# A change to a kernel

A Trainium2 kernel in raw Bass. Each change is traced through the code before it is run; then its result is given, and at the end why.

## The inputs

From the reference program:

~~~python
D_MODEL = 1024
BATCH = 1
SEQ = 256
DEPTH = 2
N_A = DEPTH // 2
PLE_DIM = 256
NORM_EPS = 1e-6
L2_EPS = 1e-6
GDN_QK_HEADS = 8
GDN_V_HEADS = 16
GDN_HEAD_DIM = 128
GDN_CONV = 4
GDN_CHUNK = 64
GDN_QK_W = GDN_QK_HEADS * GDN_HEAD_DIM
GDN_V_W = GDN_V_HEADS * GDN_HEAD_DIM
GDN_CONV_W = 2 * GDN_QK_W + GDN_V_W
GDN_IN_W = GDN_CONV_W + GDN_V_W + 2 * GDN_V_HEADS
NSA_HEADS = 16
NSA_GROUPS = 4
NSA_HEAD_DIM = 64
NSA_REP = NSA_HEADS // NSA_GROUPS
CMP_BLOCK = 32
CMP_STRIDE = 16
CMP_HIDDEN = 256
SEL_BLOCK = 64
SEL_TOPK = 16
WINDOW = 512
Q_BLOCK = 128
FORCED_SCORE = 1e4
NSA_Q_W = NSA_HEADS * NSA_HEAD_DIM
NSA_QG_W = NSA_Q_W + 3 * NSA_HEADS
NSA_KV_W = 6 * NSA_GROUPS * NSA_HEAD_DIM
FFN_HIDDEN = ((8 * D_MODEL + 3 * 256 - 1) // (3 * 256)) * 256
kernel_name = "yoco_gdn_nsa_hybrid"
_drawn_inputs = setup_inputs
def setup_inputs(seed: int = 0) -> dict:
    key = jax.random.key(seed)
    ks = jax.random.split(key, 24)
    f32 = jnp.float32
    n_b = DEPTH - N_A
    def nrm(k, shape, fan_in):
        return jax.random.normal(k, shape, f32) * (fan_in ** -0.5)
    def gain(k, shape):
        return 1.0 + 0.05 * jax.random.normal(k, shape, f32)
    dt = jnp.exp(jax.random.uniform(ks[10], (N_A, GDN_V_HEADS), f32, math.log(1e-3), math.log(1e-1)))
    return {
        "x": jax.random.normal(ks[0], (BATCH, SEQ, D_MODEL), f32),
        "p": jax.random.normal(ks[1], (DEPTH, BATCH, SEQ, PLE_DIM), f32),
        "mix_pre_norm": gain(ks[2], (DEPTH, D_MODEL)),
        "mix_post_norm": gain(ks[3], (DEPTH, D_MODEL)),
        "ffn_pre_norm": gain(ks[4], (DEPTH, D_MODEL)),
        "ffn_post_norm": gain(ks[5], (DEPTH, D_MODEL)),
        "gdn_w_in": nrm(ks[6], (N_A, D_MODEL, GDN_IN_W), D_MODEL),
        "gdn_conv_w": nrm(ks[7], (N_A, GDN_CONV, GDN_CONV_W), GDN_CONV),
        "gdn_a_log": jnp.log(jax.random.uniform(ks[8], (N_A, GDN_V_HEADS), f32, 1.0, 16.0)),
        "gdn_dt_bias": dt + jnp.log(-jnp.expm1(-dt)),
        "gdn_o_norm": gain(ks[9], (N_A, GDN_HEAD_DIM)),
        "gdn_w_out": nrm(ks[11], (N_A, GDN_V_W, D_MODEL), GDN_V_W),
        "kv_norm": gain(ks[12], (D_MODEL,)),
        "kv_w": nrm(ks[13], (D_MODEL, NSA_KV_W), D_MODEL),
        "cmp_pos": 0.1 * jax.random.normal(ks[14], (2, CMP_BLOCK, NSA_HEAD_DIM), f32),
        "cmp_w1": nrm(ks[15], (2, CMP_BLOCK * NSA_HEAD_DIM, CMP_HIDDEN), CMP_BLOCK * NSA_HEAD_DIM),
        "cmp_w2": nrm(ks[16], (2, CMP_HIDDEN, NSA_HEAD_DIM), CMP_HIDDEN),
        "nsa_w_qg": nrm(ks[17], (n_b, D_MODEL, NSA_QG_W), D_MODEL),
        "nsa_w_o": nrm(ks[18], (n_b, NSA_Q_W, D_MODEL), NSA_Q_W),
        "ffn_w_in": nrm(ks[19], (DEPTH, D_MODEL, 2 * FFN_HIDDEN), D_MODEL),
        "ffn_w_out": nrm(ks[20], (DEPTH, FFN_HIDDEN, D_MODEL), FFN_HIDDEN),
        "ple_w_in": nrm(ks[21], (DEPTH, PLE_DIM, D_MODEL), PLE_DIM),
        "ple_w_gate": nrm(ks[22], (DEPTH, D_MODEL, D_MODEL), D_MODEL),
    }
def setup_inputs(seed=0):
    import zlib
    import numpy as np
    out = dict(_drawn_inputs(seed))
    spreads = {}
    factors = {}
    for name, (base, spread) in spreads.items():
        noise = np.random.default_rng([zlib.crc32(name.encode()), seed]).standard_normal(out[name].shape)
        drawn = base * np.exp(spread * noise) if base else spread * noise
        out[name] = __import__('jax').numpy.asarray(drawn.astype(out[name].dtype))
    for name, factor in factors.items():
        out[name] = (out[name] * factor).astype(out[name].dtype)
    return out
~~~

## The kernel

This version passes the check below. Parts that the changes do not touch are left out, as marked.

~~~python
from contextlib import ExitStack
import concourse.bass as bass
from concourse import mybir
P = 128
T = 256
TT = T // P
DM = 1024
KD = DM // P
HK, HV, HD = 8, 16, 128
CONVW = (2 * HK + HV) * HD
FFN = 2816
KF = FFN // P
NH, NG, ND = 16, 4, 64
NR = NH // NG
# ... lines 15 to 54 left out
def build(nc, x, p, mix_pre_norm, mix_post_norm, ffn_pre_norm, ffn_post_norm, gdn_w_in, gdn_conv_w, gdn_a_log,
          gdn_dt_bias, gdn_o_norm, gdn_w_out, kv_norm, kv_w, cmp_pos, cmp_w1, cmp_w2, nsa_w_qg, nsa_w_o,
          ffn_w_in, ffn_w_out, ple_w_in, ple_w_gate, out):
    with ExitStack() as ctx:
        def sb(name, shape, dt=F32):
            return ctx.enter_context(nc.sbuf_tensor(name, shape, dt))
        def sem(name):
            return ctx.enter_context(nc.semaphore(name))
# ... lines 63 to 84 left out
        ident = sb("ident", [P, P])
# ... lines 86 to 105 left out
        gates = sb("gates", [P, TT, 3 * NH])
# ... lines 107 to 117 left out
        cst = sb("cmp_stats", [P, 3, TT * NH])
# ... lines 119 to 128 left out
                    n *= v
                v = base[:, used[0]:used[0] + n]
                used[0] += n
                assert used[0] <= base.shape[1], used[0]
                names = "abcde"[:len(shape)]
                return v.rearrange(f"p ({' '.join(names)}) -> p {' '.join(names)}", **dict(zip(names, shape))) \
                    if len(shape) > 1 else v
            return take
        ar = views(gdn[:, 8192:])
        rows = ar(P)
        crows = ar(P)
        wba = ar(KD, 2 * HV)
        wgt = ar(KD, 3 * NH)
        ar = views(gdn)
        dA = ar(2, 4, P)
        dQ = ar(2, 4, P)
        eq = ar(4, P)
        gtri = ar(2, 4, P)
        W = ar(2, 4, P)
        TTp = ar(2, 2, P)
        ktok = ar(2, 2, P)
        yb = ar(2, 2, P)
        bv = ar(2, 4, P)
        Ss = ar(4, P)
        vn = ar(2, 4, P)
        osb = ar(2, 4, P)
        zs = ar(TT, 4, P)
        ar = views(scrf)
        osq = ar(4, P)
        Ap = ar(2, 8, 64)
        Wp = ar(2, 2, P)
        acc = views(gdn[:, 10752:])(4, 2, T)
        xn = y
        qkvf = qkvT[:, :, :].rearrange("p a b -> p (a b)")
        pw1 = qkvf.rearrange("p (v c n) -> p v c n", v=2, c=16)
        ar = views(scrf[:, 2048:4096])
        sil = ar(2, TT, T)
        hdn = ar(2, TT, T)
        ar = views(gdn[:, 4096:])
        kdup = ar(2, NG, T)
        vtk = ar(TT, 2, T)
        ckv = ar(2, 2, T)
        ablk = ar(2, 16, 61)
        hid = ar(2, 2, 60)
        vrep = ar(NG, ND)
        cb = ar(2, 2)
# ... lines 175 to 180 stand in the diff
        vz = ar(NG, NR, ND)
        pr0 = ar(2, 2, 2, P)
        pr1 = ar(2, 2, 2, T)
        pts = ar(2, 2, 2, 3, P)
        ps = ctx.enter_context(nc.psum_tensor("ps", [P, 8, 512], F32))
        def bank(b, *shape):
            n = 1
            for v in shape:
                n *= v
            v = ps[:, b, 0:n]
            names = "abcd"[:len(shape)]
            return v.rearrange(f"p ({' '.join(names)}) -> p {' '.join(names)}", **dict(zip(names, shape))) \
                if len(shape) > 1 else v
        def over(ap, axis, n):
            shape = list(ap.shape)
            shape.insert(axis, n)
            return ap.unsqueeze(axis).to_broadcast(shape)
        def gain(col, k):
            return vecs[:, col + k:col + k + 1]
        MIXPRE, MIXPOST, FFNPRE, FFNPOST, KVN, ONORM, POS = (0, 8), (16, 24), (32, 40), (48, 56), 64, 72, 96
        landed = [sem("landed0"), sem("landed1")]
        ring = landed + [sem(f"ring{i}") for i in range(2, RING)]
        S = {}
        for name in ("wt_act wt_dve hi_done lo_done hi_first lo_first unit_done x_in x_in1 w_first vec0_in vec_in small_in gain_in "
                     "cst_pool cst_dve mixg_ps mixg_sb xn_act xn_dve xt_ps h_ready "
                     "h_sq sq_ready root_done rpost_done xhi_done xlo_done vec_ps vec_sb pre_root rcol_done rb_ps rpre_done "
                     "res_ps res_sb ss_b fin_ps tr_ps ht_ps g_ps ple_m kv_ps v_sb kv_sb q_sb tk_ps tk_sb ba_ps ba_dve ba_act "
                     "tap_done conv_dve conv_extra conv_done silu_done l2_sq sum_ps sum_sb sumt_ps l2_dve l2_root cum_ps cum_act cum_dve "
                     "gtri_done kq_ps dA_ps dA_ex dQ_ps dQ_ex eq_ps eq_ex a_sb qk_sb qdec_sb kt_ps ktok_sb vt_ps bv_sb w_init "
                     "y_ps y_sb t_ps t_sb ap_sb wp_sb zq_hi zq_lo hi_half wq_hi mk_dve p0_act mx0_dve z_ps w_upd u_ps vn_sb fv_sb s_ps s_sb ks_ps r1_sb o_ps o_sb o_sq on_dve on_root on_rec ot_sb "
                     "ot_ps ohi_done olo_done zs_sb "
                     "sg_done hid_done fhi_done flo_done pt_ps phi_done plo_done sgm_done "
                     "ablk_act ablk_dve pts_act w1_in hid_ps hb_sb hid_sb kc_ps kc_sb "
                     "gt_ps gt_dve gt_done cs_ps cs_dve cs_act pct_ps pct_sb fx_dve "
                     "sc_ps mx_dve p_act rl_dve pw_dve ptr_ps av_ps ahi alo out_st").split():
            S[name] = sem(name)
        def block_copies(copy, v, done, between=None):
            for par in range(2):
                if par and between:
                    between()
                for e in range(2):
                    src = ckv[64 * e:64 * e + 64, v].rearrange("p t (n c r) -> p c t n r", c=8, r=2)[:, :, :, :, par]
                    dst = ablk[64 * par:64 * par + 64, v, :, 0:60].rearrange("p c (t e n) -> p c t e n", t=2, e=2)
                    for half in range(2):
                        for t in range(2):
                            last = copy(dst[:, 8 * half:8 * half + 8, t, e, :], src[:, :, t, half:half + NC], *cargs(v))
                        last.then_inc(done, 1)
            copy(ablk[:, v, :, 60], vecs[:, POS + 16 * v:POS + 16 * v + 16], *cargs(v)).then_inc(done, 1)
        def cargs(v):
            return (ACT.Copy,) if v == 0 else ()
# ... lines 231 to 271 left out
        def _(sp):
            def halves(q, dst, src, n):
                for e in range(2):
                    part = slice(0, n // 2) if e == 0 else slice(n // 2, n)
# ... lines 276 to 309 left out
            for u in range(1, 2 * PAIRS["qkv"]):
# ... lines 311 to 313 left out
                for part in (slice(0, 4), slice(4, 8)):
# ... lines 315 to 344 left out
        def _(pool):
# ... lines 346 to 369 left out
            sel(ident[:, :], ident[:, :], ALU.not_equal, 1.0, 0, [[-1, P]], 1)
# ... lines 371 to 373 left out
            sel(identb[:, :], ident[:, :], ALU.is_ge, 0.0, 0, [[0, P]], 0)
# ... lines 375 to 388 left out
            for part in range(8):
                pool.wait_ge(S["unit_done"], U0["fin0"] + 2 * part + 2)
                pool.dma_start(pw1[:, part // 4, 4 * (part % 4):4 * (part % 4) + 4, :],
# ... lines 392 to 396 left out
        def _(pe):
            mm = nc.tensor.matmul
            def transpose(o, i):
                return nc.tensor.transpose(o, i, ident[:, :])
            def unit_products(q, b, xh, xl, tile, k, start, stop):
                o, col = bank(b, 2, T)[:, tile, :], k * UW + tile * P
                mm(o, whi[:, q, col:col + P], xh(k), start=start, stop=False, skip_group_check=True)
                mm(o, whi[:, q, col:col + P], xl(k), start=False, stop=False, skip_group_check=True)
                return mm(o, wlo[:, q, col:col + P], xh(k), start=False, stop=stop, skip_group_check=True)
# ... lines 406 to 411 left out
            def token_products(q, n, b, xs, a, kk, k0, first, end):
                hi, lo = xs(k0 + kk, a)
                o, w_h, w_l = bank(b, NW), whi[:, q, kk * NW:(kk + 1) * NW], wlo[:, q, kk * NW:(kk + 1) * NW]
                mm(o, hi, w_h, start=first and kk == 0, stop=False, skip_group_check=True)
                mm(o, hi, w_l, start=False, stop=False, skip_group_check=True)
                return mm(o, lo, w_h, start=False, stop=end and kk == n - 1, skip_group_check=True)
# ... lines 418 to 444 left out
            def token(a):
                return slice(a * P, (a + 1) * P)
# ... lines 447 to 473 left out
            def logit_rows(c0, n, b, hi_k, lo_k):
                o, cols = ps[0:n, b, 0:T], slice(c0, c0 + n)
                for k in range(KD):
                    mm(o, wtok[:, 0, k, cols], hi_k(k), start=k == 0, stop=False)
                    mm(o, wtok[:, 0, k, cols], lo_k(k), start=False, stop=False)
                    last = mm(o, wtok[:, 1, k, cols], hi_k(k), start=False, stop=k == KD - 1)
                last.then_inc(S["tk_ps"], 1)
            def logit_cols(n, b, count, done):
                pe.wait_ge(S["tk_sb"], count)
                for a in range(TT):
                    last = nc.tensor.transpose(bank(b, TT, n)[:, a, :], tkr[0:n, a * P:(a + 1) * P], ident[0:n, 0:n])
# ... lines 485 to 487 left out
            nc.tensor.transpose(bank(0, 16), rows[0:16, :], ident[0:16, 0:16]).then_inc(S["mixg_ps"], 1)
# ... lines 489 to 496 left out
            def rstd_rows(n, b):
                pe.wait_ge(S["rcol_done"], n)
                for a in range(TT):
                    last = mm(bank(b, TT, P)[:, a, :], rcol[:, a:a + 1].to_broadcast([P, P]), ident[:, :], start=True,
                              stop=True)
                last.then_inc(S["rb_ps"], 1)
            def head_sums(u):
                pe.wait_ge(S["l2_sq"], u + 1)
                for tile in range(2):
                    n = 2 * u + tile
                    last = mm(ps[0:16, 0, 0:T], selt[:, 15 - n:31 - n], scr[:, n, :], start=n == 0, stop=n == 15,
                              skip_group_check=True)
# ... lines 509 to 522 left out
            for u in range(1, 2 * PAIRS["qkv"]):
# ... lines 524 to 534 left out
                if u == 11:
                    pe.wait_ge(S["sum_sb"], 1)
                    for a in range(TT):
                        last = nc.tensor.transpose(bank(4, TT, 16)[:, a, :], tkr[0:16, token(a)], ident[0:16, 0:16])
# ... lines 539 to 542 left out
            mm(bank(6, 2, 32)[:, 0, :], tri_le[:, :], gflat, start=True, stop=True)
            mm(bank(6, 2, 32)[:, 1, :], tri_gt[:, :], gflat, start=True, stop=True).then_inc(S["cum_ps"], 1)
            def decay_rows(j, c):
# ... lines 546 to 549 left out
                mm(o, identb[:, :], over(causb[:, :], 1, 4), start=True, stop=False, skip_group_check=True)
                for n in range(4):
                    last = mm(o[:, n, :], gtri[:, c, n, :], tri_gt[:, :], start=False, stop=n == 3, skip_group_check=True)
                last.then_inc(S["dA_ps"], 1)
            def delta(j):
                def keys(c):
# ... lines 556 to 561 left out
                    for i in range(2):
                        k_, q_ = qkvT[:, HK + 2 * j + i, token(c)], qkvT[:, 2 * j + i, token(c)]
                        mm(bank(2 + c, 4, P)[:, i, :], k_, k_, start=True, stop=True)
                        last = mm(bank(2 + c, 4, P)[:, 2 + i, :], k_, q_, start=True, stop=True)
# ... lines 566 to 582 left out
                def y_products(v, c):
# ... lines 584 to 590 left out
                    for n in range(2):
                        pair = slice(2 * n, 2 * n + 2)
                        r = odd(W[:, c, pair, :], b) if v else odd(over(ident[:, :], 1, 2), b)
# ... lines 594 to 597 left out
                        last = mm(bank((4, 0)[c], 2, P)[:, n, :], a_, r, start=True, stop=True)
# ... lines 599 to 606 left out
                def z_products(v, c):
# ... lines 608 to 612 left out
                    for n in range(2):
                        last = mm(bank(2 + c, 2, P)[:, n, :], TTp[:, c, n, :] if v else even0[:, :], yb[:, c, n, :],
# ... lines 615 to 644 left out
                mm(bank(1, 4, P), ones[:, :], gtri[:, 1], start=True, stop=True).then_inc(S["eq_ps"], 1)
# ... lines 646 to 658 left out
                for n in range(4):
                    last = mm(bank(4, 4, P)[:, n, :], W[:, 0, n, :], bv[:, 0, n, :], start=True, stop=True)
# ... lines 661 to 664 left out
                for n in range(4):
                    last = mm(bank(2, 4, P)[:, n, :], ktok[:, 0, n // 2, :], bv[:, 0, n, :], start=True, stop=True)
# ... lines 667 to 670 left out
                for n in range(4):
                    last = mm(bank(4, 4, P)[:, n, :], qkvT[:, HK + 2 * j + n // 2, P:T], Ss[:, n, :], start=True, stop=True)
                last.then_inc(S["ks_ps"], 1)
                for n in range(4):
                    last = mm(bank(1, 4, P)[:, n, :], dQ[:, 0, n, :], vn[:, 0, n, :], start=True, stop=True)
# ... lines 676 to 680 left out
                for n in range(4):
                    last = mm(bank(2, 4, P)[:, n, :], W[:, 1, n, :], bv[:, 1, n, :], start=True, stop=True)
                last.then_inc(S["u_ps"], 1)
                pe.wait_ge(S["qdec_sb"], j + 1)
                for n in range(4):
                    mm(bank(3, 4, P)[:, n, :], eq[:, n, :], Ss[:, n, :], start=n == 0, stop=False, skip_group_check=True)
# ... lines 687 to 689 left out
                for n in range(4):
                    last = mm(bank(3, 4, P)[:, n, :], dQ[:, 1, n, :], vn[:, 1, n, :], start=False, stop=n == 3,
                              skip_group_check=True)
# ... lines 693 to 710 left out
            def ffn_and_ple(layer):
# ... lines 712 to 754 left out
                post_stage(fout_, FOUT_K, ((2, 3), (0, 1)), hidden_tok,
                           lambda k: pe.wait_ge(S["flo_done"], blocks + k // 2 + 1) if k % 2 == 0 else None, after_first)
                def gate_spot(k, a):
                    return bank((2, 0)[a] + k // 4, 4, P)[:, k % 4, :]
                pe.wait_ge(S["plo_done"], layer + 1)
                for u in range(2):
                    pe.wait_ge(S["lo_done"], U0[pin_] + u + 1)
                    for c in range(2):
                        for a in range(TT):
                            o, s, col = bank(4 + 2 * c + a, NW), place(pin_, u), u * DM + c * NW
                            mm(o, phl[:, u, token(a)], whi[:, s, col:col + NW], start=u == 0, stop=False, skip_group_check=True)
                            mm(o, phl[:, u, token(a)], wlo[:, s, col:col + NW], start=False, stop=False, skip_group_check=True)
                            last = mm(o, phl[:, 2 + u, token(a)], whi[:, s, col:col + NW], start=False, stop=u == 1,
                                      skip_group_check=True)
                    last.then_inc(S["unit_done"], 1)
                    turned_rows(u, hb + 4, gate_spot)
                g0 = x0 + 16
                for c in range(2):
                    for u in range(2):
                        pe.wait_ge(S["lo_done"], U0[gate_] + 2 * c + u + 1)
                        if u == 0:
                            pe.wait_ge(S["xlo_done"], g0 + (2, 4)[c])
                        unit_by_token(place(gate_, u), 4, ((2, 3), (0, 1))[c], x_tok, 4 * u, u == 0, u == 1, "g_ps" if u else None,
                                      (lambda k, a: pe.wait_ge(S["xlo_done"], g0 + 2 * a + u + 1)) if c == 0 else None)
                        if layer == 0 and (c, u) == (1, 0):
                            shared_turned(0)
            def shared_turned(c):
                pe.wait_ge(S["h_ready"], 8 + 2 * c + 2)
                for a in range(TT):
                    for k in range(4 * c, 4 * c + 4):
                        last = transpose(bank(4 + 2 * c + k % 2, 2, T)[:, k // 2 - 2 * c, token(a)], h[:, a, k * P:(k + 1) * P])
                last.then_inc(S["ht_ps"], 1)
            ffn_and_ple(0)
            pe.wait_ge(S["lo_done"], U0["kv"] + 1)
            unit_by_token(place("kv", 0), 4, (2, 3), big_tok8, 0, True, False, None,
                          lambda k, a: pe.wait_ge(S["xlo_done"], 28 + k + 1), lambda: shared_turned(1))
            pe.wait_ge(S["lo_done"], U0["kv"] + 2)
            unit_by_token(place("kv", 1), 4, (2, 3), big_tok8, 4, False, True, "kv_ps",
                          lambda k, a: pe.wait_ge(S["xlo_done"], 28 + k + 1))
            rstd_rows(3, 1)
            for u in range(2, 6):
                if u == 3:
                    pe.wait_ge(S["rpre_done"], 2)
                if u > 3:
                    pe.wait_ge(S["v_sb"], u - 3)
                stage_unit("kv", u % 2, bighi, biglo8, u // 2, u - 2)
            pe.wait_ge(S["w1_in"], 128)
# ... lines 802 to 814 stand in the diff
            logit_cols(3 * NH, 7, 2, S["gt_ps"])
            pe.wait_ge(S["hid_sb"], 4)
            for e in range(2):
                last = mm(bank(6, 60), w2k[:, e].rearrange("p d n -> p (d n)"), hid[:, 0, e, :], start=e == 0, stop=e == 1)
            last.then_inc(S["kc_ps"], 1)
            pe.wait_ge(S["gt_dve"], 2)
            for gr in range(NG):
                for e in range(2):
                    last = mm(ps[0:60, 7, gr * ND:(gr + 1) * ND],
                              hrep[:, gr, e, :], w2v[:, e, :], start=e == 0, stop=e == 1)
            last.then_inc(S["kc_ps"], 1)
            def cmp_scores(hf, b):
                for a in range(TT):
                    for m in range(4):
                        last = mm(bank(b, TT, 4, 2 * NC)[:, a, m, :], qT[:, 4 * hf + m, token(a)],
                                  kcz[:, 2 * hf + m // 2].rearrange("p e n -> p (e n)"), start=True, stop=True)
                last.then_inc(S["cs_ps"], 1)
            def cmp_turned(hf, b):
                pe.wait_ge(S["cs_dve"], 9 * hf + 9)
                for gg in range(2):
                    for a in range(TT):
                        last = transpose(bank(b, 2, T)[0:60, gg, token(a)],
                                         cs[:, hf, a, NR * gg:NR * gg + NR, :].rearrange("p h n -> p (h n)"))
                last.then_inc(S["pct_ps"], 1)
            halves = (slice(0, 64), slice(64, 128))
            def scores(p, t):
                g = p // 2
                if p:
                    pe.wait_ge(S["p_act" if t else "p0_act"], 2 * p)
                o = [bank(2 + 2 * e, 2, T) if t else bank(3 + 2 * e, 2, P) for e in range(2)]
                for b in range(2):
                    for e in range(2):
                        mm(o[e][:, b, :], qT[halves[e], p, token(t)], kdup[halves[e], b, g, 0:(t + 1) * P], start=b == 0,
                           stop=False, skip_group_check=True)
                for half in range(2):
                    for e in range(2):
                        last = mm(o[e][:, :, t * P:(t + 1) * P], maskh[halves[e], 0, half, :],
                                  over(maskh[halves[e], 1, half, :], 1, 2), start=False, stop=half == 1, skip_group_check=True)
                        if half:
                            last.then_inc(S["sc_ps"], 1)
            def turned(p, e):
                for b in range(2):
                    pe.wait_ge(S["pw_dve"], 4 * p + 2 * e + b + 1)
                    if p or e:
                        pe.wait_ge(S["pts_act"], 4 * p + 2 * e + b - 1)
                    if p == 0 and b == 0:
# ... lines 861 to 868 left out
            def output(p):
# ... lines 870 to 878 left out
                o = [ps[halves[e], par, 0:T] for e in range(2)]
                for b in range(2):
                    vb = [vtk[:, s, b, ND * g:ND * g + ND] for s in range(2)]
                    for e in range(2):
                        mm(o[e], vb[0], pts[:, par, e, b, 0:2, :].rearrange("p s q -> p (s q)"), start=b == 0, stop=False,
                           skip_group_check=True)
                    for e in range(2):
                        mm(o[e][:, P:T], vb[1], pts[:, par, e, b, 2, :], start=False, stop=False, skip_group_check=True)
                for e in range(2):
                    last = mm(o[e], vz[:, g, 2 * par + e, :], pct[:, g, :], start=False, stop=True, skip_group_check=True)
# ... lines 889 to 928 left out
        def _(act):
# ... lines 930 to 934 left out
            def split(stage, q, i=0):
# ... lines 936 to 948 left out
                A(whi[:, place(stage, q), c0:c0 + n], ring_raw(u) if stage == "qkv" else raw[:, q, 0:n],
                  ACT.Copy).then_inc(S["hi_done"], 1)
            def split_halves(stage, q):
                act.wait_ge(landed[q], 16 * U0[stage] + 16 + 16 * q - RING_OFF)
                act.wait_ge(S["unit_done"], U0[stage] + q - 1)
                for part, done in ((slice(0, 2 * NW), "hi_half"), (slice(2 * NW, 4 * NW), "hi_done")):
                    A(whi[:, place(stage, q), part], raw[:, q, part], ACT.Copy).then_inc(S[done], 1)
            act.wait_ge(S["cst_dve"], 1)
            act.dma_start(rows[0:16], mix_pre_norm.rearrange("a (k p) -> (a k) p", p=P)).then_inc(S["vec0_in"], 16)
            def pre_norm(n, ready):
# ... lines 959 to 963 left out
                A(rcol[:, :], ssq[:, 2, :], ACT.Sqrt, bias=epsc[:, 0:1], scale=1.0 / DM).then_inc(S["pre_root"], 1)
            def x_item(n, dst, src, scale=None):
                if n >= 2:
                    act.wait_ge(S["xlo_done"], n - 1)
                if scale is None:
                    A(dst, src, ACT.Copy).then_inc(S["xhi_done"], 1)
                else:
                    A(dst, src, ACT.Copy, scale=scale).then_inc(S["xhi_done"], 1)
            def root(n, a):
                act.wait_ge(S["ss_b"], n + 1)
                act.wait_ge(S["sq_ready"], 4 * n + 2 + a + 1)
                A(rpost[:, a:a + 1], ssq[:, 1, a:a + 1], ACT.Sqrt, bias=wbias[:, a:a + 1],
# ... lines 976 to 1008 left out
            A(rcol[:, :], ssq[:, 2, :], ACT.Sqrt, bias=epsc[:, 0:1], scale=1.0 / DM).then_inc(S["pre_root"], 1)
            act.wait_ge(S["rcol_done"], 1)
            A(xn[:, 0, :], h[:, 0, :], ACT.Copy, scale=rcol[:, 0:1]).then_inc(S["xn_act"], 1)
            act.wait_ge(S["mixg_sb"], 1)
            for k in range(KD):
                act.wait_ge(S["xt_ps"], k + 1)
                A(xhi[:, k, :], bank((k + 1) % 8, T), ACT.Copy, scale=mixg[:, k:k + 1]).then_inc(S["xhi_done"], 1)
                if k == 1:
                    act.wait_ge(S["w_first"], 16)
                    A(whi[:, 0, 0:4 * UW], raw[:, 0, 0:4 * UW], ACT.Copy).then_inc(S["hi_first"], 1)
                if k == 3:
                    act.wait_ge(landed[0], 16)
                    A(whi[:, 0, 4 * UW:], raw[:, 0, 4 * UW:], ACT.Copy).then_inc(S["hi_done"], 1)
            split("qkv", 1)
            table(ACT.Silu)
            def taps(u):
# ... lines 1025 to 1029 left out
                for n in range(2):
                    A(acc[:, u % 4, n, :], bank(QKV_BANKS[u % 4], 2, T)[:, n, :], ACT.Copy,
                      scale=cw[:, 3, 2 * u + n:2 * u + n + 1]).then_inc(S["tap_done"], 1)
            def silu_qkv(u):
                act.wait_ge(S["conv_done"], u + 1)
                A(qkvT[:, 2 * u:2 * u + 2, :], acc[:, u % 4], ACT.Silu).then_inc(S["silu_done"], 1)
# ... lines 1036 to 1038 left out
            for u in range(14):
# ... lines 1040 to 1043 left out
                if u == 3:
                    act.wait_ge(S["small_in"], 16 * 9)
                    A(wtok[:, 0, :, 0:2 * HV], wba, ACT.Copy).then_inc(S["wt_act"], 1)
                    A(wtok[:, 0, :, 2 * HV:], wgt, ACT.Copy).then_inc(S["wt_act"], 1)
                if u == 11:
# ... lines 1049 to 1052 left out
                    table(ACT.Silu)
# ... lines 1054 to 1056 left out
            def quarter(u, part):
# ... lines 1058 to 1061 left out
                c4 = slice(part * 512, (part + 1) * 512)
                A(whi[:, q, c4], raw[:, q, c4], ACT.Copy).then_inc(S["hi_done" if part == 3 else "zq_hi"], 1)
# ... lines 1064 to 1073 left out
            def delta(j):
                def turned(v, c):
                    act.wait_ge(S["t_ps"], 12 * j + 2 * (v - 1) + c + 1)
                    A(TTp[:, c], bank((5, 1)[c], 2, P), ACT.Copy).then_inc(S["t_sb"], 1)
                def w_packed(v, c):
                    act.wait_ge(S["w_upd"], 14 * j + 2 * (v - 1) + c + 1)
                    act.wait_ge(S["w_init"], 2 * j + c + 1)
                    A(Wp[:, c].rearrange("p n (h i) -> p (n h) i", i=64).rearrange("p h (m b) -> p h m b", b=1 << v),
                      even(W[:, c], 1 << v), ACT.Copy).then_inc(S["wp_sb"], 1)
                def a_packed(v):
# ... lines 1084 to 1087 left out
                    A(Ap[:, v % 2].rearrange("p h (m b) -> p h m b", b=1 << v),
                      even(dA.rearrange("p c h i -> p (c h) i"), 1 << v), ACT.Copy).then_inc(S["ap_sb"], 1)
                if j:
                    act.wait_ge(S["u_ps"], 2 * j)
                for c in range(2):
                    A(even(W[:, c], 1), even(over(ident[:, :], 1, 4), 1), ACT.Copy).then_inc(S["w_init"], 1)
# ... lines 1094 to 1096 left out
                for c in range(2):
                    act.wait_ge(S["dQ_ps"], 2 * j + c + 1)
                    A(dQ[:, c], bank((5, 1)[c], 4, P), ACT.Copy).then_inc(S["dQ_ex"], 1)
# ... lines 1100 to 1102 left out
                A(ktok, bank(5, 2, 2, P), ACT.Copy).then_inc(S["ktok_sb"], 1)
# ... lines 1104 to 1123 left out
                A(Ss, bank(2, 4, P), ACT.Copy).then_inc(S["s_sb"], 1)
                if j < 3:
                    silu_qkv(13 + j)
                else:
                    table(ACT.Silu)
                act.wait_ge(S["unit_done"], U0["z"] + 2 * j + 2)
                for a in range(TT):
                    A(zs[:, a], bank(6 + a, 4, P), ACT.Silu).then_inc(S["zs_sb"], 1)
# ... lines 1132 to 1149 left out
            def o_out(c, j):
# ... lines 1151 to 1153 left out
                A(osb[:, c], bank((1, 3)[c], 4, P), ACT.Copy).then_inc(S["o_sb"], 1)
# ... lines 1155 to 1161 left out
            def o_split_hi_part(j, banks):
                for half in range(2):
                    act.wait_ge(S["ot_ps"], 2 * j + half + 1)
                    A(osplit[:, 2 * HK + 4 * j + 2 * half:2 * HK + 4 * j + 2 * half + 2, :], bank(banks[half], 2, T), ACT.Copy,
# ... lines 1166 to 1173 left out
            def ffn_and_ple(layer):
# ... lines 1175 to 1181 left out
                def silu_part(i, par, a):
# ... lines 1183 to 1186 left out
                    A(sil[:, par, a, :], bank(2 * par + a, 2, T)[:, 0, :], ACT.Silu,
                      scale=rcol[:, a:a + 1]).then_inc(S["sg_done"], 1)
                def hidden_hi(i, par):
                    act.wait_ge(S["tr_ps"], i + (blocks + 1))
                    A(big[:, bass.ds(i * 2, 2), :], bank(4 + par, 2, T), ACT.Copy).then_inc(S["fhi_done"], 1)
# ... lines 1192 to 1205 left out
                table(ACT.Silu)
# ... lines 1207 to 1211 left out
                def extra(u):
                    if u == 2:
                        hidden_hi(10, 0)
                    if u == 3:
                        act.wait_ge(S["pt_ps"], layer + 1)
                        A(phl[:, 0:2, :], bank(6, 2, T), ACT.Copy).then_inc(S["phi_done"], 1)
# ... lines 1218 to 1223 left out
                        x_item(x0 + 16 + 2 * a + hh, xhi[:, 4 * hh:4 * hh + 4, a * P:(a + 1) * P],
                               bank((2, 0)[a] + hh, 4, P))
                split(gate_, 1)
                def ends(c, a):
                    return (slice(0, 256), slice(256, NW)) if (layer, c, a) == (1, 1, 1) else (slice(0, NW),)
                def sigmoid(c, a):
                    if a == 0:
                        act.wait_ge(S["g_ps"], 2 * layer + c + 1)
                    else:
                        act.wait_ge(S["unit_done"], U0[gate_] + 2 * c + 2)
                    if c:
                        act.wait_ge(S["h_ready"], hb + 8 + a + 1)
                    for part in ends(c, a):
                        A(sgm[:, a, part], bank(((2, 3), (0, 1))[c][a], NW)[:, part], ACT.Sigmoid).then_inc(S["sgm_done"], 1)
                split(gate_, 0, 1)
                sigmoid(0, 0)
                split(gate_, 1, 1)
                sigmoid(0, 1)
                if layer == 0:
                    split("kv", 0)
                    shared_part(0)
                sigmoid(1, 0)
                sigmoid(1, 1)
            def shared_part(c):
                act.wait_ge(S["ht_ps"], 5 + c)
                for k in range(4 * c, 4 * c + 4):
                    x_item(28 + k, big[:, k, :], bank(4 + 2 * c + k % 2, 2, T)[:, k // 2 - 2 * c, :], gain(KVN, k))
            post(0, "gout", ((0, 6), (2, 7)), "fin0", o_split_hi)
            ffn_and_ple(0)
            split("kv", 1)
            shared_part(1)
            split("kv", 0, 1)
            pre_norm(3, lambda a: 8 + 2 + a + 1)
            act.wait_ge(S["rcol_done"], 3)
            act.wait_ge(S["kv_ps"], 1)
            A(vtk[:, 0], bank(2, 2, T), ACT.Copy, scale=rcol[:, 0:1]).then_inc(S["v_sb"], 1)
            split("kv", 1, 1)
            A(vtk[:, 1], bank(3, 2, T), ACT.Copy, scale=rcol[:, 1:2]).then_inc(S["v_sb"], 1)
            act.wait_ge(S["rb_ps"], 1)
            A(rpre[:, :], bank(1, T), ACT.Copy).then_inc(S["rpre_done"], 1)
            A(rq, bank(1, T), ACT.Copy, scale=ND ** -0.5).then_inc(S["rpre_done"], 1)
            for k in range(KD):
                x_item(36 + k, xhi[:, k, :], bank(4 + 2 * (k // 4) + k % 2, 2, T)[:, (k // 2) % 2, :], gain(MIXPRE[1], k))
            split("kv", 0, 2)
            act.wait_ge(S["kv_sb"], 1)
            block_copies(A, 0, S["ablk_act"], lambda: split("kv", 1, 2))
# ... lines 1270 to 1279 stand in the diff
            A(gates[:, :, :], gates[:, :, :], ACT.Sigmoid).then_inc(S["gt_done"], 1)
            table(ACT.Exp)
            def cmp_exp(hf):
                act.wait_ge(S["cs_dve"], 9 * hf + 4)
                A(cs[:, hf], cs[:, hf], ACT.Exp).then_inc(S["cs_act"], 1)
            def cmp_copy(hf, b):
                act.wait_ge(S["pct_ps"], hf + 1)
                A(pct[0:60, 2 * hf:2 * hf + 2, :], ps[0:60, b, 0:512].rearrange("p (a b) -> p a b", a=2),
                  ACT.Copy).then_inc(S["pct_sb"], 1)
            def exps(p):
                for e in range(2):
                    i, s1, s0 = 2 * (p % 2) + e, bank(2 + 2 * e, 2, T), bank(3 + 2 * e, 2, P)
                    act.wait_ge(S["mx0_dve"], 2 * p + e + 1)
                    if p >= 2:
                        act.wait_ge(S["ptr_ps"], 4 * p + 2 * e - 6)
                    for b in range(2):
                        last = A(pr0[:, p % 2, e, b, :], s0[:, b, :], ACT.Exp, bias=hst[:, i, 1, b:b + 1],
                                 accum_out=hst[:, i, 2, b:b + 1])
                    last.then_inc(S["p0_act"], 1)
                    act.wait_ge(S["mx_dve"], 2 * p + e + 1)
                    for b in range(2):
                        last = A(pr1[:, p % 2, e, b, :], s1[:, b, :], ACT.Exp, bias=hst[:, i, 1, 2 + b:3 + b],
                                 accum_out=hst[:, i, 2, 2 + b:3 + b])
                    last.then_inc(S["p_act"], 1)
            def turned(p, e):
                if p >= 2:
                    act.wait_ge(S["av_ps"], p - 1)
                for b in range(2):
                    act.wait_ge(S["ptr_ps"], 4 * p + 2 * e + b + 1)
                    A(pts[:, p % 2, e, b], bank(6 + b, 3, P), ACT.Copy).then_inc(S["pts_act"], 1)
            def out_hi(p):
                act.wait_ge(S["av_ps"], p + 1)
                A(big[:, p, :], bank(p % 2, T), ACT.Copy).then_inc(S["ahi"], 1)
            def wo_quarter(m):
                u, part = divmod(m, 4)
                if part == 0:
                    act.wait_ge(landed[u], 16 * U0["wo"] + 16 + 16 * u - RING_OFF)
                    act.wait_ge(S["unit_done"], U0["wo"] + u - 1)
                c4 = slice(part * 512, (part + 1) * 512)
                A(whi[:, place("wo", u), c4], raw[:, u, c4], ACT.Copy).then_inc(S["hi_done" if part == 3 else "wq_hi"], 1)
            exps(0)
            cmp_exp(0)
            turned(0, 0)
            turned(0, 1)
            exps(1)
            cmp_copy(0, 0)
# ... lines 1326 to 1344 left out
        def _(dve):
# ... lines 1346 to 1354 left out
            def split_half(stage, q, part):
# ... lines 1356 to 1359 left out
                cols = slice(2 * NW * part, 2 * NW * (part + 1))
# ... lines 1361 to 1364 left out
            for t, v in ((rows, 0.0), (ident[:, :], 0.0), (epsc[:, 0:1], EPS), (epsc[:, 1:2], 1.0), (ones[:, :], 1.0),
# ... lines 1366 to 1412 left out
            def logit_copy(n, b, count):
                dve.wait_ge(S["tk_ps"], count)
                V.tensor_copy(tkr[0:n, :], ps[0:n, b, 0:T]).then_inc(S["tk_sb"], 1)
# ... lines 1416 to 1473 left out
            for u in range(15):
                if u == 10:
                    dve.wait_ge(S["sum_ps"], 1)
                    V.tensor_copy(tkr[0:16, :], ps[0:16, 0, 0:T]).then_inc(S["sum_sb"], 1)
# ... lines 1478 to 1486 left out
                if u == 4:
                    for n, (cols, w) in enumerate(((slice(0, 2 * HV), wba), (slice(2 * HV, 80), wgt))):
                        dve.wait_ge(S["wt_act"], n + 1)
                        V.tensor_tensor(wtok[:, 1, :, cols], w, wtok[:, 0, :, cols], ALU.subtract).then_inc(S["wt_dve"], 1)
                if u == 6:
                    logit_copy(2 * HV, 6, 1)
# ... lines 1493 to 1498 left out
            def quarter(u, part):
# ... lines 1500 to 1504 left out
                c4 = slice(part * 512, (part + 1) * 512)
# ... lines 1506 to 1513 left out
            def delta(j):
# ... lines 1515 to 1525 left out
                def y_out(v, c):
                    dve.wait_ge(S["y_ps"], 14 * j + 2 * v + c + 1)
                    m = masks[:, v, :] if v else ident[:, :]
                    V.tensor_tensor(yb[:, c], bank((4, 0)[c], 2, P), over(m, 1, 2), ALU.mult).then_inc(S["y_sb"], 1)
                def update(v, c):
# ... lines 1531 to 1536 left out
                    V.tensor_tensor(w, w if v else odd(over(ident[:, :], 1, 4), 1), z, ALU.subtract).then_inc(S["w_upd"], 1)
# ... lines 1538 to 1634 left out
            def post(n, name, banks, following, ready, extra=None, x_part=None):
# ... lines 1636 to 1652 left out
                for a in range(TT):
# ... lines 1654 to 1660 left out
                    for hh in range(2):
                        part = slice(hh * NW, (hh + 1) * NW)
# ... lines 1663 to 1666 left out
            def ffn_x_part(layer, a, ks):
                for k in ks:
                    tok = slice(a * P, (a + 1) * P)
                    x_item((8, 44)[layer] + (k // 4) * 8 + a * 4 + k % 4, xlo[:, k, tok],
                           bank(4 + 2 * a + k % 2, 4, P)[:, k // 2, :], xhi[:, k, tok], gain(FFNPRE[layer], k))
            def ffn_and_ple(layer):
# ... lines 1673 to 1717 left out
                def ends(c, a):
                    return (slice(0, 256), slice(256, NW)) if (layer, c, a) == (1, 1, 1) else (slice(0, NW),)
# ... lines 1720 to 1723 left out
                        dve.wait_ge(S["sgm_done"], m)
                        V.tensor_tensor(sgm[:, a, part], sgm[:, a, part], bank(4 + 2 * c + a, NW)[:, part],
                                        ALU.mult).then_inc(S["ple_m"], 1)
                        dve.wait_ge(S["ple_m"], m)
                        hh = h[:, a, c * NW + part.start:c * NW + part.stop]
                        V.tensor_tensor(hh, hh, sgm[:, a, part], ALU.add).then_inc(S["h_ready"], 1)
                split(gate_, 0, 1)
                ple(0, 0)
                split(gate_, 1, 1)
                ple(0, 1)
                if layer == 0:
                    split("kv", 0)
                    shared_part(0)
                ple(1, 0)
                ple(1, 1)
            def shared_part(c):
                for k in range(4 * c, 4 * c + 4):
                    x_item(28 + k, big[:, KD + k, :], bank(4 + 2 * c + k % 2, 2, T)[:, k // 2 - 2 * c, :], big[:, k, :],
                           gain(KVN, k))
            post(0, "gout", ((0, 6), (2, 7)), "fin0", 0, o_split_lo, lambda a, ks: ffn_x_part(0, a, ks))
            ffn_and_ple(0)
            split("kv", 1)
            shared_part(1)
            split("kv", 0, 1)
            rstd(3)
            split("kv", 1, 1)
            for k in range(KD):
                x_item(36 + k, xlo[:, k, :], bank(4 + 2 * (k // 4) + k % 2, 2, T)[:, (k // 2) % 2, :], xhi[:, k, :],
                       gain(MIXPRE[1], k))
            def times_row(dst, b, stage, u, row, done):
                dve.wait_ge(S["unit_done"], U0[stage] + u + 1)
                return V.tensor_tensor(dst, bank(b, 2, T), over(row, 1, 2), ALU.mult).then_inc(S[done], 1)
            dve.wait_ge(S["rpre_done"], 2)
            times_row(ckv[:, 0], 0, "kv", 2, rpre[:, :], "kv_sb")
            split("kv", 0, 2)
            times_row(ckv[:, 1], 1, "kv", 3, rpre[:, :], "kv_sb")
            split("kv", 1, 2)
            dve.wait_ge(S["kv_sb"], 2)
            block_copies(V.tensor_copy, 1, S["ablk_dve"])
            for b in range(2):
                dve.wait_ge(S["unit_done"], U0["kv"] + 5 + b)
                for e in range(2):
                    src = slice(64 * e, 64 * e + 64)
                    for d in range(2):
                        dst = kdup[64 * d:64 * d + 64, b].rearrange("p (t h) s -> p t h s", h=2)[:, :, e, :]
                        last = V.tensor_tensor(dst, bank(2 + b, 2, T)[src], over(rpre[src, :], 1, 2), ALU.mult)
# ... lines 1770 to 1778 stand in the diff
                              over(hid[:, 1, e, :].rearrange("p (g n) -> p g n", g=NG), 2, NR))
            V.memset(pct, 0.0)
            V.memset(vz, 0.0)
            for n, m in enumerate((identb, causb)):
                for e in range(2):
                    for half in range(2):
                        last = V.tensor_copy(maskh[64 * e:64 * e + 64, n, half, :], m[64 * half:64 * half + 64, :])
            last.then_inc(S["mk_dve"], 1)
            def q_out(u):
                times_row(qT[:, 2 * u:2 * u + 2, :], u % 2, "q", u, rq, "q_sb")
            def maxima(p, e, t):
                dve.wait_ge(S["sc_ps"], 4 * p + 2 * t + e + 1)
                i, o = 2 * (p % 2) + e, bank(2 + 2 * e, 2, T) if t else bank(3 + 2 * e, 2, P)
                V.tensor_reduce(out=hst[:, i, 1, 2 * t:2 * t + 2], in_=o, axis=AX, op=ALU.max,
                                negate=True).then_inc(S["mx_dve" if t else "mx0_dve"], 1)
            n_cs = [0]
            def csw(ins):
                ins.then_inc(S["cs_dve"], 1)
                n_cs[0] += 1
                dve.wait_ge(S["cs_dve"], n_cs[0])
            def cmp_shifted(hf, b):
                dve.wait_ge(S["cs_ps"], hf + 1)
                csf, m = cs[:, hf].rearrange("p a h n -> p (a h) n"), cst[:, 0, 16 * hf:16 * hf + 16]
                csw(V.tensor_tensor(cs[:, hf], bank(b, TT, NH // 2, NC), over(cmask[:, :, :], 2, NH // 2), ALU.add))
                csw(V.tensor_reduce(out=m, in_=csf, axis=AX, op=ALU.max))
                csw(V.tensor_scalar(m, m, -1e25, None, ALU.max))
                csw(V.tensor_tensor(csf, csf, over(m, 2, NC), ALU.subtract))
            def cmp_weighted(hf):
                dve.wait_ge(S["cs_act"], hf + 1)
                csf = cs[:, hf].rearrange("p a h n -> p (a h) n")
                l, w = cst[:, 1, 16 * hf:16 * hf + 16], cst[:, 2, 16 * hf:16 * hf + 16]
                csw(V.tensor_reduce(out=l, in_=csf, axis=AX, op=ALU.add))
                csw(V.tensor_scalar(l, l, 1e-30, None, ALU.max))
                csw(V.reciprocal(l, l))
                dve.wait_ge(S["gt_done"], 1)
                g4 = gates[:, :, :].rearrange("p a (h b) -> p a h b", b=3)
                csw(V.tensor_tensor(w.rearrange("p (a h) -> p a h", a=TT), l.rearrange("p (a h) -> p a h", a=TT),
                                    g4[:, :, 8 * hf:8 * hf + 8, 0], ALU.mult))
                csw(V.tensor_tensor(csf, csf, over(w, 2, NC), ALU.mult))
            n_rl = [0]
            def weights(p, e):
                i, par, head = 2 * (p % 2) + e, p % 2, 2 * p + e
                dve.wait_ge(S["p_act"], 2 * p + e + 1)
                l = hst[:, i, 2, :]
                l2 = l.rearrange("p (a b) -> p a b", a=TT)
                V.reciprocal(l, l).then_inc(S["rl_dve"], 1)
# ... lines 1825 to 1839 left out
            for a in range(TT):
                V.tensor_scalar(gates[:, a, :], bank(7, TT, 3 * NH)[:, a, :], rcol[:, a:a + 1], None,
# ... lines 1842 to 1845 left out
            for e in range(2):
                half = slice(64 * e, 64 * e + 64)
                V.tensor_copy(kcz[half, :, e, :], ps[half, 6, 0:60].rearrange("p (g n) -> p g n", g=NG)).then_inc(S["kc_sb"], 1)
            V.tensor_copy(vrep[0:60], ps[0:60, 7, 0:256].rearrange("p (g d) -> p g d", g=NG)).then_inc(S["kc_sb"], 1)
            def wo_quarter(m):
# ... lines 1851 to 1855 left out
                c4 = slice(part * 512, (part + 1) * 512)
# ... lines 1857 to 1915 left out
~~~

## The check

Each version is built for the chip and then run in the instruction-level simulator with its race detector on. The run must end, and the outputs must be finite and agree with the reference within bounds. A version can fail by a data race, a semaphore race, a deadlock, NaN or inf, wrong values, a read of memory that it has not written, or a refusal by the build. The simulator fills memory that was never written with NaN and refuses most reads of bytes that still belong to an earlier tile. The race detector takes semaphore waits and drains, with what follows from them, as order. Queue order serves between TensorE's matmuls and transposes, except in the row-tile case below; on another engine it does not order a compute instruction's write after an earlier compute instruction's read, whatever the distance. It also counts as data races, when nothing orders them, two engines on one PSUM bank and 32-partition quadrant, reads included; two matmuls from different row tiles of one tiling mode into one bank and quadrant; and two Pool instructions in which different Q7 cores both read or both write the same 16 partitions, the cores being counted from each operand's start partition. A wait on an engine's compute instruction covers its earlier compute instructions. Most reads of SBUF or PSUM bytes last written under another tensor's name are refused, padding included.

## Change 1, to the kernel above

~~~diff
--- before.py
+++ after.py
@@ -175,6 +175,7 @@
         hrep = ar(NG, 2, 60)
         cs = ar(2, TT, NH // 2, NC)
         rq = ar(T)
+        hpre = ar(256)
         qT = scr[:, 0:8, :]
         ar = views(qkvf)
         pct = ar(NG, T)
@@ -802,13 +803,19 @@
             pe.wait_ge(S["ablk_act"], 9)
             pe.wait_ge(S["ablk_dve"], 9)
             pe.wait_ge(S["xlo_done"], 44)
-            for v in range(2):
-                for e in range(2):
-                    for c in range(16):
-                        last = mm(bank(4 + v, 2, 61)[:, e, :], pw1[:, v, c, e * P:(e + 1) * P], ablk[:, v, c, :],
-                                  start=c == 0, stop=c == 15)
+            for c in range(16):
+                for v in range(2):
+                    last = mm(ps[64 * v:64 * v + 61, 4, 0:256], ablk[:, v, c, :], pw1[:, v, c, :], start=c == 0, stop=c == 15,
+                              skip_group_check=True)
             last.then_inc(S["hid_ps"], 1)
             logit_rows(2 * HV, 3 * NH, 7, x_hi, x_lo)
+            pe.wait_ge(S["hb_sb"], 2)
+            for v in range(2):
+                rows_ = slice(64 * v, 64 * v + 61)
+                for e in range(2):
+                    last = nc.tensor.transpose(bank(5, 2, 2, 61)[:, v, e, :], hpre[rows_, e * P:(e + 1) * P],
+                                               ident[rows_, rows_])
+            last.then_inc(S["hid_ps"], 1)
             for q in range(2):
                 pe.wait_ge(S["kv_sb"], q + 1)
                 stage_unit("q", q, x_hi, x_lo, 0, q)
@@ -1270,10 +1277,12 @@
             split("q", 0)
             split("q", 1)
             table(ACT.Silu)
-            act.wait_ge(S["hb_sb"], 2)
+            act.wait_ge(S["hid_ps"], 1)
+            A(hpre[0:61, :], ps[0:61, 4, 0:256], ACT.Copy).then_inc(S["hb_sb"], 1)
+            act.wait_ge(S["hb_sb"], 4)
             for v in range(2):
                 for e in range(2):
-                    A(hid[:, v, e, :], bank(4 + v, 2, 61)[:, e, 0:60], ACT.Silu, bias=cb[:, v, e:e + 1]).then_inc(S["hid_sb"], 1)
+                    A(hid[:, v, e, :], bank(5, 2, 2, 61)[:, v, e, 0:60], ACT.Silu, bias=cb[:, v, e:e + 1]).then_inc(S["hid_sb"], 1)
             split("q", 0, 1)
             split("q", 1, 1)
             act.wait_ge(S["gt_dve"], 2)
@@ -1770,9 +1779,11 @@
                 last.then_inc(S["kv_sb"], 1)
                 split("q", b)
             dve.wait_ge(S["hid_ps"], 1)
+            V.tensor_copy(hpre[64:125, :], ps[64:125, 4, 0:256]).then_inc(S["hb_sb"], 1)
+            logit_copy(3 * NH, 7, 2)
+            dve.wait_ge(S["hid_ps"], 2)
             for v in range(2):
-                V.tensor_copy(cb[:, v], bank(4 + v, 2, 61)[:, :, 60]).then_inc(S["hb_sb"], 1)
-            logit_copy(3 * NH, 7, 2)
+                V.tensor_copy(cb[:, v], bank(5, 2, 2, 61)[:, v, :, 60]).then_inc(S["hb_sb"], 1)
             dve.wait_ge(S["hid_sb"], 4)
             for e in range(2):
                 V.tensor_copy(hrep[:, :, e, :].rearrange("p g (r n) -> p g r n", r=NR),
~~~

### Trace

**Step 1. Hunks in order.**
- Views: adds `hpre = ar(256)`, 256 fp32 columns of `gdn`, after `rq`.
- PE: the `hid_ps` products swap operands. `ablk` becomes stationary and `pw1` moving, writing bank 4, partitions 0:61 and 64:125, columns 0:256. After `logit_rows` (bank 7), a wait `hb_sb >= 2` and four transposes of `hpre` into bank 5 are added, with a second `hid_ps` increment.
- ACT: waits `hid_ps >= 1`, copies rows 0:61 of bank 4 to `hpre`, increments `hb_sb`, then waits `hb_sb >= 4`. The Silu reads move to bank 5.
- DVE: copies rows 64:125 to `hpre`, runs `logit_copy`, waits `hid_ps >= 2`, and copies column 60 of bank 5 to `cb` with two `hb_sb` increments.

**Step 2. Does `hpre` fit, and over what?** With NC = 15 (60 = NG·NC), the views from `gdn[:, 4096:]` sum as 2048 + 1024 + 1024 + 1952 + 240 + 256 + 4 + 480 + 480 + 256 = 7764. Thus `hpre` covers `gdn` columns 11860 to 12115. `acc = views(gdn[:, 10752:])(4, 2, T)` already needs 12800 columns, so the assert holds. The earlier printed owner of those columns is `acc`, which `silu_qkv` consumes in the qkv and delta stages, long before `hid_ps`. The delta views end at 10240. The tensor name remains `gdn`. This closes.

**Step 3. Are the new products legal and equal?** For c = 0, v = 0 the stationary operand is `ablk[:, 0, 0, :]`, K = 128 and M = 61. The moving operand is `pw1[:, 0, 0, :]`, N = 256, and the output is `ps[0:61, 4, 0:256]`. For v = 1 the output starts at partition 64, a legal column tile. A middle trip, c = 7, has start and stop false for both. The last, c = 15, has stop true. Bank 4 needs 256·4 = 1024 bytes, under 2 KiB. Each result is the transpose of the old one, so column 60 of `ablk` becomes row 60 or 124.

**Step 4. Do the interleaved groups clear each other?** Both groups are open in bank 4. The v = 0 start clears quadrants 0 and 1; the v = 1 start clears quadrants 2 and 3. The Trainium skill's PSUM page puts the zero region at bank × written quadrants, so they are independent. These are different column tiles on one row tile (K is all 128 partitions), so sharing a bank is allowed there.

**Step 5. Do the two bank 4 readers collide?** ACT reads `ps[0:61, 4, 0:256]`, quadrants 0 and 1. DVE reads `ps[64:125, 4, 0:256]`, quadrants 2 and 3. Both wait for `hid_ps >= 1`, issued after the last product. PE meanwhile writes bank 7. There is no overlap.

**Step 6. `hb_sb` values.** ACT adds 1 and DVE adds 1, giving 2, which releases PE. Could one of DVE's `cb` increments satisfy PE's wait in place of ACT's? Those follow `dve.wait_ge(S["hid_ps"], 2)`, and PE makes `hid_ps` 2 only after passing `pe.wait_ge(S["hb_sb"], 2)`. They cannot. The final value is 4, which releases the Silu reads after both `cb` copies.

**Step 7. Deadlock.** PE runs products, `hid_ps` = 1, `logit_rows`, `tk_ps`, then waits. ACT runs its copy after `table(ACT.Silu)`; DVE runs its copy first and then `logit_copy`, whose `tk_ps` increment was issued before PE's wait. PE reaches 2, transposes, and sets `hid_ps` = 2. DVE writes `cb`; ACT then proceeds. The order has no cycle in printed lines. The body of `stage_unit` is left out, but it follows the transposes.

**Step 8. Are transpose inputs written?** v = 0 reads rows 0:61, written by ACT; v = 1 reads rows 64:125, written by DVE. Rows 61 to 63 are neither written nor read. `ident[64:125, 64:125]` lies on the diagonal and is an identity. Output `bank(5, 2, 2, 61)` takes 244 columns, 976 bytes, on 128 partitions.

**Step 9. Row tiles of the transposes.** For v = 0, `hpre[0:61, ...]` and `ident[0:61, 0:61]` contract over 61 partitions starting at 0: row tile 0, 64 rows high. For v = 1 both operands start at partition 64 and again span 61: row tile 64, 64 rows high. M is 128 in all four, so the tiling mode is the same. Outputs by (v, e):
- (0,0): bank 5, columns 0 to 60, all four quadrants.
- (0,1): columns 61 to 121.
- (1,0): columns 122 to 182, all four quadrants.
- (1,1): columns 183 to 243.

Does anything order (0,1) before (1,0)? The loop contains only `last = nc.tensor.transpose(...)`. The single increment comes after the loop, and PE has no wait between trips. Queue order does not serve across row tiles. The Trainium skill's PSUM page says different row tiles may not access one bank at the same time, that software must synchronise them, and that disjoint columns do not help: two such writes into one bank × quadrant raise the collision. Disjoint columns therefore do not close the suspicion. The half-height products in `scores` show the contrast: `o = [bank(2 + 2 * e, 2, T) ...]` gives each row half its own bank. Here v = 0 and v = 1 share bank 5. The fault stands.

**Step 10. Bank 5 and bank 4 neighbours.** Before: `pe.wait_ge(S["xlo_done"], 44)` follows the x items' reads of banks 4 to 7. After: PE waits `hid_sb >= 4` before the key products, which covers the Silu reads, and those follow `cb`. ACT and DVE reads of bank 5 are ordered by `hb_sb >= 4`. Nothing further is found.

**Step 11. Weighing.** Values, semaphores, space and initialisation trace clean. The row-tile conflict between transposes (0,1) and (1,0) is present on every schedule, since they are adjacent on PE with no wait. It is met before any output is compared. The forecast is a race report on PSUM bank 5.

Verdict before the run: it fails with a data race (chance of passing: 5 in 100).

### Result

The version failed with a data race.

~~~text
PsumBankConflict: PSUM bank conflict (core 0): PE WRITE(ps) and the earlier PE WRITE(ps) both use PSUM bank 5, partitions 0-31, and nothing orders them: the earlier instruction is PE instruction #3145 and engine PE is only synchronized with PE instructions through #3119. PSUM collision: two Tensor Engine matmuls from different row tiles (stationary operands at SBUF partitions 0 and 64, tiling mode 64x128) write the same PSUM bank quadrant (partitions 0-127 and 0-127) without ordering. The PE array runs different row tiles of one tiling mode concurrently; on trn2 this is NRT error 1004 (PSUM_COLLISION) at 4 or more fp32 columns per matmul and silently wrong sums at 1-2 columns.
Prior Instruction I-3948 :  PE Matmult out=[dt.float32@ps_set+2621:[[4096, 128], [1, 61]]] in=[dt.float32@ident_set:[[128, 61], [1, 61]], dt.float32@gdn_set+11988:[[12800, 61], [1, 128]]] start_tensor_calc=True stop_tensor_calc=True is_transpose=True tile_size=(64, 128) tile_position=(0, 0) 
Current Instruction I-3949 :  PE Matmult out=[dt.float32@ps_set+2682:[[4096, 128], [1, 61]]] in=[dt.float32@ident_set+8256:[[128, 61], [1, 61]], dt.float32@gdn_set+831060:[[12800, 61], [1, 128]]] start_tensor_calc=True stop_tensor_calc=True is_transpose=True tile_size=(64, 128) tile_position=(64, 0) 
~~~

## Trying a fix

Step 9 found this. I-3948 is its (0,1), `ps_set+2621`, row tile 0; I-3949 is (1,0), `ps_set+2682`, row tile 64. Both use bank 5. Each `v` needs its own bank; bank 4 is free once `hb_sb` reaches 2.

~~~diff
--- before.py
+++ after.py
@@ -814,5 +814,5 @@
                 rows_ = slice(64 * v, 64 * v + 61)
                 for e in range(2):
-                    last = nc.tensor.transpose(bank(5, 2, 2, 61)[:, v, e, :], hpre[rows_, e * P:(e + 1) * P],
+                    last = nc.tensor.transpose(bank(4 + v, 2, 61)[:, e, :], hpre[rows_, e * P:(e + 1) * P],
                                                ident[rows_, rows_])
             last.then_inc(S["hid_ps"], 1)
@@ -1283,5 +1283,5 @@
             for v in range(2):
                 for e in range(2):
-                    A(hid[:, v, e, :], bank(5, 2, 2, 61)[:, v, e, 0:60], ACT.Silu, bias=cb[:, v, e:e + 1]).then_inc(S["hid_sb"], 1)
+                    A(hid[:, v, e, :], bank(4 + v, 2, 61)[:, e, 0:60], ACT.Silu, bias=cb[:, v, e:e + 1]).then_inc(S["hid_sb"], 1)
             split("q", 0, 1)
             split("q", 1, 1)
@@ -1784,5 +1784,5 @@
             dve.wait_ge(S["hid_ps"], 2)
             for v in range(2):
-                V.tensor_copy(cb[:, v], bank(5, 2, 2, 61)[:, v, :, 60]).then_inc(S["hb_sb"], 1)
+                V.tensor_copy(cb[:, v], bank(4 + v, 2, 61)[:, :, 60]).then_inc(S["hb_sb"], 1)
             dve.wait_ge(S["hid_sb"], 4)
             for e in range(2):
~~~

Row tile 0 now writes only bank 4 and row tile 64 only bank 5. Reusing bank 4 is the new risk, but both `hpre` copies finish before `hb_sb` reaches 2, which PE awaits. DVE and then ACT read the new banks under the unchanged `hid_ps` and `hb_sb` counts. Each bank holds 122 columns. A later fault resting on left-out lines could still show, though a pass is likely. Chance of passing: 88 in 100.

The patched version passed the check.

The pass confirms that one bank per row tile removes the conflict. The patch cures the fault and adds no wait; it gives up only the packing of four outputs into bank 5. "Each `v` needs its own bank" is too strict: a wait between the two `v` trips would also order the row tiles. That was not run. The patched version was not run on a chip.

## Why change 1 failed

The deciding rule stands in the message and in the Trainium skill's PSUM page: different row tiles may not write one bank and quadrant at once, and software must order them. Before the change, the `hid_ps` products contracted over all 128 partitions, so no second row tile arose there.

The fault is one that a chip would meet: each transpose writes 61 fp32 columns, and the message gives error 1004 on trn2 at four or more per matmul. This kernel itself was not run on one.

The trace in hindsight. The forecast before the first run was right, and by the real cause. Step 9 decided it: it set out the row tiles and looked for a wait between the adjacent transposes.

Step 2 is false in one number: "The delta views end at 10240". Eight views of 1024 columns and five of 512 give 10752, exactly where `acc` begins. The conclusion about `hpre` stands, since it starts at 11860, which the message's offsets confirm.

The patched version keeps the interleaved products, the `hpre` copies and the `hb_sb` handshake, so the check accepts what steps 3 to 7 closed. Step 7 left the body of `stage_unit` unread; it comes after the transposes.

To carry over. When a change makes TensorE use different row tiles of one tiling mode, as operands at partitions 0 and 64 with 33 to 64 rows each do here, check that no two of them write the same PSUM bank and 32-partition quadrant without a wait between them; disjoint columns and queue order are not enough.
